# A change to a kernel

A Trainium2 kernel in Tile for eight cores. Each change is traced through the code before it is run; then its result is given, and at the end why.

## The inputs

From the reference program:

~~~python
D_MODEL = 1024
BATCH = 1
SEQ = 1024
DEPTH = 1
CHUNK = 64
EPS = 1e-6
SSM_HEADS = 16
SSM_HEAD_DIM = 64
SSM_D_INNER = SSM_HEADS * SSM_HEAD_DIM
SSM_GROUPS = 2
SSM_STATE = 128
SSM_CONV = 4
SSM_XBC = SSM_D_INNER + 2 * SSM_GROUPS * SSM_STATE
GDN_HEADS = 8
GDN_DK = 128
GDN_DV = 128
GDN_KEY = GDN_HEADS * GDN_DK
GDN_VAL = GDN_HEADS * GDN_DV
GDN_CONV = 4
GDN_QKV = 2 * GDN_KEY + GDN_VAL
D_FF = 4 * D_MODEL
FFN_CONV = 3
PLE_DIM = 256
IN_SIZES = (SSM_D_INNER, SSM_XBC, SSM_HEADS, GDN_QKV, GDN_VAL, GDN_HEADS, GDN_HEADS, 2 * D_MODEL)
IN_SPLITS = tuple(sum(IN_SIZES[:j + 1]) for j in range(len(IN_SIZES) - 1))
D_IN = sum(IN_SIZES)
kernel_name = 'hybrid_ssd_deltanet_parallel_gated_block'
~~~

The reference program's inputs, by name, type and shape, before any split over the cores:

~~~text
x: bfloat16 [1, 1024, 1024]
p: bfloat16 [1, 1, 1024, 256]
g_mix_pre: bfloat16 [1, 1024]
w_in: bfloat16 [1, 1024, 8736]
conv_ssm_w: bfloat16 [1, 4, 1536]
conv_ssm_b: bfloat16 [1, 1536]
ssm_dt_bias: bfloat16 [1, 16]
ssm_a_log: bfloat16 [1, 16]
ssm_d: bfloat16 [1, 16]
ssm_norm_g: bfloat16 [1, 1024]
conv_gdn_w: bfloat16 [1, 4, 3072]
gdn_dt_bias: bfloat16 [1, 8]
gdn_a_log: bfloat16 [1, 8]
gdn_norm_g: bfloat16 [1, 128]
w_br_ssm: bfloat16 [1, 1024, 1024]
w_br_gdn: bfloat16 [1, 1024, 1024]
w_out: bfloat16 [1, 1024, 1024]
g_mix_post: bfloat16 [1, 1024]
g_ffn_pre: bfloat16 [1, 1024]
w_ffn_gate: bfloat16 [1, 1024, 4096]
w_ffn_up: bfloat16 [1, 1024, 4096]
conv_ffn_w: bfloat16 [1, 3, 4096]
conv_ffn_b: bfloat16 [1, 4096]
w_ffn_down: bfloat16 [1, 4096, 1024]
g_ffn_post: bfloat16 [1, 1024]
w_ple_gate: bfloat16 [1, 1024, 1024]
w_ple_proj: bfloat16 [1, 256, 1024]
g_ple_post: bfloat16 [1, 1024]
~~~

## The kernel

This version passes the check below.

~~~python
import contextlib
import numpy as np
import ml_dtypes
import concourse.bass as bass
from concourse import mybir
from concourse.kernels.custom_comms.mesh import (
    tile_mesh_allgather_device,
    tile_mesh_alltoall_device,
)
F = mybir.ActivationFunctionType
ALU = mybir.AluOpType
BF = mybir.dt.bfloat16
F32 = mybir.dt.float32
G8 = [list(range(8))]
P = 128
S = 1024
D = 1024
HW = 130
EPS = 1e-6
NEG = -1e30
LNEXP = "natural_log_exp_and_others"
def input_shard_spec():
    ax = ("core_a", "core_b", "hbm")
    return {"x": (None, ax, None), "p": (None, None, ax, None)}
def _consts():
    i = np.arange(128)[:, None]
    j = np.arange(128)[None, :]
    mats = [
        (i == j) * 1.0,
        np.ones((128, 128)),
        (i <= j) * 1.0,
        np.where(j >= i, 0.0, NEG),
        np.where(j > i, 0.0, NEG),
    ]
    for b in (1, 2, 4, 8, 16, 32, 64):
        low = (i // (2 * b) == j // (2 * b)) & (i % (2 * b) >= b) & (j % (2 * b) < b)
        mats.append((i == j) * 1.0 - low * 1.0)
    low = (i // 2 == j // 2) & (j % 2 >= 1) & (i % 2 < 1)
    mats.append((i == j) * 1.0 - low * 1.0)
    sel = ((i % 16) == np.arange(16)[None, :]) * 1.0
    mats.append(sel)
    return np.concatenate(mats, axis=1).astype(ml_dtypes.bfloat16)
def _bc(ap, n, axis):
    shape = list(ap.shape)
    a = ap.unsqueeze(axis)
    shape.insert(axis, n)
    return a.to_broadcast(shape)
def kernel(tc, ins, outs):
    nc = tc.nc
    out = outs[0]
    x_d = ins["x"][0]
    w_in = ins["w_in"][0]
    gpid = nc.gpsimd.partition_id()
    ggrp = gpid // 4
    tpid = nc.tensor.partition_id()
    tq = tpid % 4
    ACT = mybir.EngineType.Activation
    DVE = mybir.EngineType.DVE
    NOSYNC = mybir.DependencyInfo(mybir.DependencyClass.NoSync, mybir.DependencyReason.DATA)
    cdram = nc.inline_tensor(_consts(), name="kconsts")
    fl = np.ones((8, 2), dtype=np.float32)
    fl[0, 0] = 0.0
    fl[0, 1] = fl[4, 1] = 0.0
    flag_d = nc.inline_tensor(fl, name="kflag")
    es = contextlib.ExitStack()
    big = es.enter_context(tc.sbuf_pool(name="big", bufs=1))
    ps = es.enter_context(tc.psum_pool(name="ps", bufs=1))
    def size(shape, dt):
        n = 2 if dt == BF else 4
        for s in shape[1:]:
            n *= s
        return (n + 31) // 32 * 32
    def at(name, shape, dt, off):
        return big.tile(shape, dt, name=name, offset=off)
    class Region:
        def __init__(self, start):
            self.o = start
        def __call__(self, name, shape, dt):
            o = self.o
            self.o += size(shape, dt)
            return at(name, shape, dt, o)
    NB = {"pj": 2, "m": 3, "f": 3}
    def bank(tag="m", shape=None, dt=F32):
        return ps.tile(shape or [P, 512], dt, name=f"ps_{tag}", tag=tag, bufs=NB[tag])
    v, s_, t_, g_ = nc.vector, nc.scalar, nc.tensor, nc.gpsimd
    def after(insts, target, reason):
        for x in insts if isinstance(insts, list) else [insts]:
            tc.add_manual_dep(
                x.ins, target.ins.name,
                mybir.DependencyInfo(mybir.DependencyClass.Sync, mybir.DependencyReason.DATA),
                reason=reason,
            )
    rp = Region(0)
    cst = rp("cst", [P, 13 * 128 + 16], BF)
    ident = cst[:, 0:128]
    ones = cst[:, 128:256]
    ucum = cst[:, 256:384]
    negi = cst[:, 384:512]
    negs = cst[:, 512:640]
    dmask = [cst[:, 640 + 128 * k:768 + 128 * k] for k in range(7)]
    dmask1t = cst[:, 640 + 128 * 7:640 + 128 * 8]
    sel = cst[0:32, 13 * 128:13 * 128 + 16]
    prg = rp("prg", [8, 128], BF)
    prA = rp("prA", [28, 128], BF)
    prB = rp("prB", [64, 128], BF)
    pr2 = rp("pr2", [96, 128], BF)
    gT = rp("gT", [P, 8], F32)
    pTA = rp("pTA", [P, 28], F32)
    pTB = rp("pTB", [P, 64], F32)
    cwT = rp("cwT", [P, 96], F32)
    scal = rp("scal", [P, 8], BF)
    flagt = rp("flagt", [P, 2], F32)
    epst = rp("epst", [P, 1], F32)
    ones1 = rp("ones1", [P, 1], F32)
    scr = rp("scr", [P, 8], F32)
    uf = rp("uf", [P, 128], F32)
    onesf = rp("onesf", [P, 128], F32)
    recvy = rp("recvy", [P, 8, HW], BF)
    recvg = rp("recvg", [P, 8, HW], BF)
    recvm = rp("recvm", [P, 8, 2 * HW], BF)
    xT = rp("xT", [P, 8, HW], BF)
    ysn = rp("ysn", [P, 8, HW], BF)
    sqb = rp("sqb", [P, 8, HW], BF)
    xrow = rp("xrow", [P, 1024], BF)
    stat = rp("stat", [P, 4 * HW], F32)
    prow = rp("prow", [P, 256], BF)
    pT = rp("pT", [P, 2, 128], BF)
    ppr = rp("ppr", [P, 1024], BF)
    cols = rp("cols", [P, 416], F32)
    dD = rp("dD", [P, 128], BF)
    dgx = rp("dgx", [P, 2, 128], BF)
    vts = rp("vts", [32, 128], BF)
    vtg = rp("vtg", [32, 128], BF)
    vhl = rp("vhl", [P, 2, 16], BF)
    vhl2 = rp("vhl2", [P, 2, 16], BF)
    wsm = rp("wsm", [P, 8, 4], BF)
    sendy = rp("sendy", [P, 8, HW], BF)
    sendg = rp("sendg", [P, 8, HW], BF)
    sendm = rp("sendm", [P, 8, 2 * HW], BF)
    rp2 = Region(rp.o)
    rp.o += 1056
    wb_off = rp.o
    wbs = rp("wbs", [P, 8, 1024], BF)
    wbg = rp("wbg", [P, 8, 1024], BF)
    wpp = at("wpp", [P, 2, 1024], BF, wb_off + 24576)
    gple = at("gple", [P, 1024], BF, wb_off + 28672)
    def tiles(r, dct):
        return [r(n, sh, BF) for n, sh in dct]
    CH = [P, 8, 128]
    a_off = rp.o
    ra = Region(a_off)
    Wt = {}
    for nm in ("k", "q", "v", "xs", "B", "C"):
        Wt[nm] = ra("W" + nm, CH, BF)
    dg = ra("dg", [P, 12, 128], BF)
    wo = at("wo", [P, 8, 1024], BF, a_off)
    b_off = a_off + 16384
    rb = Region(b_off)
    hT = [rb(f"hT{i}", [P, 8, 512], BF) for i in range(2)]
    for nm in ("z", "gate", "mg0", "mg1"):
        Wt[nm] = rb("W" + nm, CH, BF)
    c_off = rb.o
    rc = Region(c_off)
    TT, Fm, X, XT, E1, E2, Eq = tiles(rc, [(n, CH) for n in ("TT", "Fm", "X", "XT", "E1", "E2", "Eq")])
    kT, qT, vT = tiles(rc, [(n, [P, S]) for n in ("kT", "qT", "vT")])
    vk = rc("vk", [P, 8, 256], BF)
    ksq = at("ksq", [P, S], BF, c_off + 2048)
    qsq = at("qsq", [P, S], BF, c_off + 4096)
    g_off = rc.o
    rg = Region(g_off)
    accs = [at(f"acc{i}", [P, 1024], F32, g_off + 4096 * i) for i in range(2)]
    uw = rg("uw", [P, 8, 256], BF)
    Qe, MT, St, kd, qkT, qdT = tiles(rg, [(n, CH) for n in ("Qe", "MT", "St", "kd", "qkT", "qdT")])
    gs = rg("gs", [P, S], BF)
    osq = [rg(f"osq{i}", [P, 512], BF) for i in range(2)]
    orl = [rg(f"orl{i}", [P, 512], F32) for i in range(2)]
    d_off = rg.o
    rd = Region(d_off)
    Ea = tiles(rd, [("Ea0", CH), ("Ea1", CH)])
    Lh = tiles(rd, [("Lh0", CH), ("Lh1", CH)])
    BT, CT = tiles(rd, [("BT", [P, S]), ("CT", [P, S])])
    Brow, xdt, xdd = tiles(rd, [(n, CH) for n in ("Brow", "xdt", "xdd")])
    Mh = tiles(rd, [("Mh0", CH), ("Mh1", CH)])
    prev = rd("prev", CH, BF)
    assert rd.o == d_off + 24576
    xsT, zs = tiles(rd, [("xsT", [P, S]), ("zs", [P, S])])
    Ch = tiles(rd, [("Ch0", CH), ("Ch1", CH)])
    mr = [rd(f"mr{i}", [P, 512], BF) for i in range(2)]
    pads = [rd(f"pad{i}", [P, 3 + 1024], BF) for i in range(3)]
    osg = [at(f"osg{i}", [P, 512], F32, rd.o - 6240 + 2048 * i) for i in range(2)]
    end_all = rd.o
    assert end_all <= 212800, end_all
    padq = at("padq", [P, 2, 260], BF, rd.o - 4160)
    bcs = rp2("bcs", [P, 528], BF)
    bcr = at("bcr", [P, 8, 528], BF, d_off + 12288)
    xsr = at("xsr", CH, BF, rd.o - 6240 - 2048)
    mine = [at(f"mine{i}", [P, 512], BF, d_off + 1024 * i) for i in range(2)]
    xn = at("xn", [P, 1024], BF, d_off + 2048)
    re = Region(d_off + 24576)
    x1 = re("x1", [P, 8, HW], F32)
    tmpa = re("tmpa", [P, 8, HW], F32)
    mixT = re("mixT", [P, 8, HW], BF)
    h2 = re("h2", [P, 8, HW], BF)
    assert re.o <= 212800, re.o
    def wload(nm, off, cnt, dst=None):
        dst = Wt[nm][:] if dst is None else dst
        return nc.sync.dma_start(out=dst, in_=w_in[:, bass.ds(off, cnt)].rearrange("(k p) f -> p k f", p=128))
    s_.dma_start(out=xrow[:], in_=x_d[:, :])
    nc.sync.dma_start(out=cst[:, 0:128], in_=cdram[:, 0:128])
    g_.dma_start(out=prg[:], in_=ins["g_mix_pre"][0, :].rearrange("(r c) -> r c", c=128))
    nc.sync.dma_start(out=cst[:, 128:], in_=cdram[:, 128:])
    pid = nc.sync.partition_id()
    grp = pid // 4
    offs = {
        "k": pid * 128 + 3600, "v": pid * 128 + 4624, "q": pid * 128 + 2576,
        "xs": pid * 128 + 1024, "B": grp * 128 + 2048, "C": grp * 128 + 2304,
        "gate": pid * 128 + 5648, "z": pid * 128, "mg0": pid * 128 + 6688, "mg1": pid * 128 + 7712,
    }
    v.memset(epst[:], EPS)
    v.memset(ones1[:], 1.0)
    for p_ in pads:
        v.memset(p_[:, 0:3], 0.0)
    s_.preload_act_table_set(LNEXP)
    wload("k", offs["k"], 128)
    wload(None, pid + 6672, 1, wsm[:, :, 0:1])
    wload(None, pid + 6680, 1, wsm[:, :, 1:2])
    wload(None, pid * 2 + 2560, 2, wsm[:, :, 2:4])
    wload("q", offs["q"], 128)
    nc.sync.dma_start(out=scal[:, 0:2], in_=ins["ssm_dt_bias"][0, bass.ds(pid * 2, 2)].partition_broadcast(P))
    nc.sync.dma_start(out=scal[:, 2:4], in_=ins["ssm_a_log"][0, bass.ds(pid * 2, 2)].partition_broadcast(P))
    nc.sync.dma_start(out=scal[:, 6:7], in_=ins["gdn_dt_bias"][0, bass.ds(pid, 1)].partition_broadcast(P))
    nc.sync.dma_start(out=scal[:, 7:8], in_=ins["gdn_a_log"][0, bass.ds(pid, 1)].partition_broadcast(P))
    nc.sync.dma_start(out=scal[:, 4:6], in_=ins["ssm_d"][0, bass.ds(pid * 2, 2)].partition_broadcast(P))
    cg = ins["conv_gdn_w"][0]
    cs = ins["conv_ssm_w"][0]
    cb = ins["conv_ssm_b"]
    for a, o in ((1, 1024), (0, 0), (2, 2048)):
        g_.dma_start(out=prA[4 * a:4 * a + 4, :], in_=cg[:, bass.ds(gpid * 128 + o, 128)])
    g_.dma_start(out=prA[12:16, :], in_=cs[:, bass.ds(gpid * 128, 128)])
    g_.dma_start(out=prA[16:20, :], in_=cs[:, bass.ds(ggrp * 128 + 1024, 128)])
    g_.dma_start(out=prA[20:24, :], in_=cs[:, bass.ds(ggrp * 128 + 1280, 128)])
    nc.sync.dma_start(out=prA[24:25, :], in_=cb[0:1, bass.ds(pid * 128, 128)])
    nc.sync.dma_start(out=prA[25:26, :], in_=cb[0:1, bass.ds(grp * 128 + 1024, 128)])
    nc.sync.dma_start(out=prA[26:27, :], in_=cb[0:1, bass.ds(grp * 128 + 1280, 128)])
    nc.sync.dma_start(out=prA[27:28, :], in_=ins["gdn_norm_g"][0:1, :])
    late = []
    late.append(wload("v", offs["v"], 128))
    for nm in ("xs", "B", "C", "z", "gate", "mg0", "mg1"):
        late.append(wload(nm, offs[nm], 128))
    late.append(nc.sync.dma_start(out=flagt[:], in_=flag_d[bass.ds(pid, 1), :].to_broadcast([P, 2])))
    r8 = lambda nme: ins[nme][0, :].rearrange("(r c) -> r c", c=128)
    for o, nme, n in ((0, "g_mix_post", 8), (8, "g_ffn_pre", 8), (16, "g_ffn_post", 8), (24, "ssm_norm_g", 8), (32, "conv_ffn_b", 32)):
        late.append(nc.sync.dma_start(out=prB[o:o + n, :], in_=r8(nme)))
    late.append(nc.sync.dma_start(out=pr2[:], in_=ins["conv_ffn_w"][0].rearrange("t (r c) -> (t r) c", c=128)))
    late.append(nc.sync.dma_start(out=prow[:], in_=ins["p"][0, 0, :, :]))
    for dst, nme in ((wbs, "w_br_ssm"), (wbg, "w_br_gdn")):
        late.append(nc.sync.dma_start(out=dst[:], in_=ins[nme][0].rearrange("(k p) f -> p k f", p=128)))
    C = {}
    co = [0]
    def col(name, n):
        o = co[0]
        co[0] += n
        C[name] = cols[:, o:o + n]
        return C[name]
    def rsq(dst, src, scale):
        s_.activation(dst, src, F.Ln, scale=scale, bias=epst[:])
        s_.activation(dst, dst, F.Exp, scale=-0.5)
    man = contextlib.ExitStack()
    man.enter_context(tc.manual_schedule(engines={ACT}))
    ss = col("ss", 1)
    rs = col("rs", 1)
    s_.activation(xn[:], xrow[:], F.Square, accum_out=ss)
    rsq(rs, ss, 1.0 / D)
    pg_ = bank("m", [P, 8], BF)
    t_.transpose(pg_[:], prg[:], ident[0:8, 0:8])
    v.tensor_copy(gT[:], pg_[:])
    v.tensor_scalar(dgx[:, 0, :], ident, rs, None, ALU.mult)
    v.scalar_tensor_tensor(dgx[:, 1, :], ident, rs, dgx[:, 0, :], ALU.mult, ALU.subtract)
    for i in range(2):
        pt = bank("f", [P, 4, 128], F32)
        for k in range(4):
            kk = i * 4 + k
            for d in range(2):
                t_.matmul(pt[:, k, :], xrow[:, kk * 128:(kk + 1) * 128], dgx[:, d, :], start=k == 0 and d == 0, stop=d == 1, skip_group_check=True)
        m3 = mine[i][:].rearrange("p (k t) -> p k t", k=4)
        if i == 0:
            v.tensor_tensor(m3, pt[:], _bc(gT[:, 0:4], 128, 2), ALU.mult)
        else:
            for k in range(4):
                lastev = s_.activation(m3[:, k, :], pt[:, k, :], F.Copy, scale=gT[:, 4 + k:5 + k])
        tile_mesh_allgather_device(tc, hT[i][:], mine[i][:], "R p f -> S p R f", replica_groups=G8)
    hk = [hT[k // 4][:].rearrange("p r (k t) -> p r k t", k=4)[:, :, k % 4, :] for k in range(8)]
    v.tensor_copy(uf[:], ucum)
    v.memset(onesf[:], 1.0)
    pt = bank("f", [P, 8, 128], BF)
    for k in range(8):
        ti = t_.transpose(pt[:, k, :], xrow[:, k * 128:(k + 1) * 128], ident)
        if k == 0:
            after(ti, lastev, "gather first")
    v.tensor_copy(xT[:, :, 2:HW], pt[:])
    pp = bank("f", [P, 28], BF)
    t_.transpose(pp[:], prA[:], ident[0:28, 0:28])
    v.tensor_copy(pTA[:], pp[:])
    def prc(i):
        return pTA[:, i:i + 1]
    for j in range(12):
        g_.tensor_scalar(dg[:, j, :], ident, prc(12 + j), None, ALU.mult)
    def proj(nm, hf, evac):
        pt = bank("pj", [P, 4, 128], F32)
        for k in range(8):
            i = t_.matmul(pt[:], Wt[nm][:, k, :], hk[k][:, hf * 4:(hf + 1) * 4, :], start=k == 0, stop=k == 7)
        evac(pt[:].rearrange("p r t -> p (r t)"), hf)
        return i
    def pad_ev(pad):
        def ev(pt, hf):
            s_.copy(pad[:, 3 + hf * 512:3 + (hf + 1) * 512], pt)
        return ev
    def conv_v(pad, acc, wbase, lo=0, n=1024):
        a = acc[:, lo:lo + n]
        i = v.tensor_scalar(a, pad[:, lo:lo + n], prc(wbase), None, ALU.mult)
        for j in range(1, 4):
            v.scalar_tensor_tensor(a, pad[:, lo + j:lo + j + n], prc(wbase + j), a, ALU.mult, ALU.add)
        return i
    def conv_t(pad, d0, dst, hf, bias):
        pt = bank("f")
        for j in range(4):
            t_.matmul(pt[:], dg[:, d0 + j, :], pad[:, j + hf * 512:j + hf * 512 + 512], start=j == 0, stop=j == 3)
        s_.activation(dst[:, hf * 512:(hf + 1) * 512], pt[:], F.Silu, bias=prc(bias))
    def c8(g2):
        return slice(g2 * 4, g2 * 4 + 4)
    def tl(c):
        return slice(c * 128, (c + 1) * 128)
    def h3(a, g2):
        return a[:, g2 * 512:(g2 + 1) * 512].rearrange("p (c f) -> p c f", c=4)
    def vrow(dst, hl, src):
        v.tensor_copy(hl[:, 0, :].rearrange("p (c f) -> p c f", f=2), src)
        v.tensor_tensor(hl[:, 1, :].rearrange("p (c f) -> p c f", f=2), src, hl[:, 0, :].rearrange("p (c f) -> p c f", f=2), ALU.subtract)
        pt = bank("m", [32, 128], BF)
        t_.transpose(pt[:], hl[:].rearrange("p a b -> p (a b)"), ident)
        return v.tensor_copy(dst[:], pt[:])
    def rowa(vt, f, g2, raw, tag):
        pt = bank(tag, [P, 4, 128], F32)
        for c in range(4):
            j = (g2 * 4 + c) * 2 + f
            t_.matmul(pt[:, c, :], sel[:, j:j + 1].to_broadcast([32, 128]), vt[:], start=c == 0, stop=raw is not None, skip_group_check=True)
        if raw is not None:
            s_.activation(raw[:, c8(g2), :], pt[:], F.Exp)
        return pt
    def rowm(pt, g2, mask, dst, bias):
        t_.matmul(pt[:], ident, _bc(mask, 4, 1), start=False, stop=True, skip_group_check=True)
        for c in range(4):
            cc = g2 * 4 + c
            s_.activation(dst[:, cc, :], pt[:, c, :], F.Exp, bias=bias(cc))
    first = proj("k", 0, pad_ev(pads[0]))
    after(late, first, "bulk loads behind the gather")
    proj("k", 1, pad_ev(pads[0]))
    conv_v(pads[0], accs[0], 4)
    pcol = bank("f", [P, 8, 4], F32)
    for t in range(8):
        for k in range(8):
            t_.matmul(pcol[:, t, :], hk[k][:, t, :], wsm[:, k, :], start=k == 0, stop=k == 7)
    x4 = col("x4", 32).rearrange("p (c f) -> p c f", f=4)
    dtb = col("dtb", 3)
    v.tensor_copy(dtb[:, 0:1], scal[:, 6:7])
    v.tensor_copy(dtb[:, 1:3], scal[:, 0:2])
    v.tensor_scalar(x4[:, :, 0:1], pcol[:, :, 0:1], -1.0, None, ALU.mult)
    v.tensor_tensor(x4[:, :, 1:4], pcol[:, :, 1:4], _bc(dtb, 8, 1), ALU.add)
    ax = col("ax", 32).rearrange("p (c f) -> p c f", f=4)
    v.scalar_tensor_tensor(ax[:], x4[:], -1.0, x4[:], ALU.mult, ALU.min)
    coef = col("coef", 3)
    s_.activation(coef[:, 0:1], scal[:, 7:8], F.Exp)
    s_.activation(coef[:, 1:3], scal[:, 2:4], F.Exp)
    v.tensor_scalar(coef[:], coef[:], -1.0, None, ALU.mult)
    s_.activation(ax[:], ax[:], F.Exp)
    s_.activation(ax[:], ax[:], F.Ln, bias=ones1[:])
    sp = col("sp", 32).rearrange("p (c f) -> p c f", f=4)
    v.scalar_tensor_tensor(sp[:], x4[:], 0.0, ax[:], ALU.max, ALU.add)
    vals = col("vals", 24).rearrange("p (c f) -> p c f", f=3)
    v.tensor_tensor(vals[:], sp[:, :, 1:4], _bc(coef, 8, 1), ALU.mult)
    pcum = bank("f", [P, 48], F32)
    vflat = vals.rearrange("p c f -> p (c f)")
    t_.matmul(pcum[:, 0:24], uf[:], vflat, start=True, stop=True)
    t_.matmul(pcum[:, 24:48], onesf[:], vflat, start=True, stop=True)
    cum = col("cum", 24).rearrange("p (c f) -> p c f", f=3)
    last = col("last", 24).rearrange("p (c f) -> p c f", f=3)
    v.tensor_copy(cum[:], pcum[:, 0:24].rearrange("p (c f) -> p c f", f=3))
    v.tensor_copy(last[:], pcum[:, 24:48].rearrange("p (c f) -> p c f", f=3))
    nac = col("nac", 16).rearrange("p (c f) -> p c f", f=2)
    v.tensor_scalar(nac[:], cum[:, :, 1:3], -1.0, None, ALU.mult)
    vrow(vts, vhl, cum[:, :, 1:3])
    for hf in range(2):
        proj("q", hf, pad_ev(pads[1]))
    conv_v(pads[1], accs[1], 0)
    for hf in range(2):
        proj("v", hf, pad_ev(pads[2]))
    s_.activation(kT[:], accs[0][:], F.Silu)
    v.tensor_tensor(ksq[:], kT[:], kT[:], ALU.mult)
    s_.activation(qT[:], accs[1][:], F.Silu)
    v.tensor_tensor(qsq[:], qT[:], qT[:], ALU.mult)
    pn = bank("m", [P, 16], F32)
    for t in range(8):
        t_.matmul(pn[:, t:t + 1], ksq[:, tl(t)], ones[:, 0:1], start=True, stop=True)
    for t in range(8):
        t_.matmul(pn[:, 8 + t:9 + t], qsq[:, tl(t)], ones[:, 0:1], start=True, stop=True)
    s_.preload_act_table_set(LNEXP)
    lnr = col("lnr", 16)
    s_.activation(lnr[:], pn[:], F.Ln, bias=epst[:])
    v.tensor_scalar(lnr[:], lnr[:], -0.5, None, ALU.mult)
    lnrk = lnr[:, 0:8]
    lnrq = lnr[:, 8:16]
    gc = cum[:, :, 0]
    V = col("V", 16).rearrange("p (c f) -> p c f", f=2)
    bias1 = col("bias1", 8)
    t1 = col("t1", 8)
    lnb = col("lnb", 8)
    v.tensor_scalar(lnb[:], sp[:, :, 0], -1.0, None, ALU.mult)
    v.tensor_tensor(t1[:], gc, lnb[:], ALU.add)
    v.tensor_tensor(V[:, :, 0], t1[:], lnrk, ALU.add)
    v.scalar_tensor_tensor(V[:, :, 1], lnrq, -0.5 * float(np.log(128.0)), gc, ALU.add, ALU.add)
    v.tensor_tensor(bias1[:], lnrk, gc, ALU.subtract)
    vlast = vrow(vtg, vhl2, V[:])
    ex = col("ex", 8 * 7)
    b8 = lambda i, n=1: ex[:, 8 * i:8 * (i + n)]
    v.tensor_copy(b8(0), lnb[:])
    v.tensor_copy(b8(1), V[:, :, 0])
    v.tensor_tensor(b8(2), bias1[:], last[:, :, 0], ALU.add)
    v.tensor_copy(ex[:, 24:40].rearrange("p (c f) -> p c f", f=2), last[:, :, 1:3])
    v.tensor_tensor(ex[:, 40:56].rearrange("p (c f) -> p c f", f=2), last[:, :, 1:3], cum[:, :, 1:3], ALU.subtract)
    dl = col("dl", 8)
    exo = col("exo", 56)
    units = [(vts, h, g2, Ea[h], Lh[h], lambda cc, h=h: nac[:, cc, h:h + 1]) for h in range(2) for g2 in range(2)]
    units += [(vtg, 1, g2, Eq, E2, lambda cc: C["bias1"][:, cc:cc + 1]) for g2 in range(2)]
    live = []
    def unit(i):
        vt, f, g2, raw, dst, bias = units[i]
        live.append(rowa(vt, f, g2, raw, "f"))
    def unit_end(i):
        vt, f, g2, raw, dst, bias = units[i]
        rowm(live[i], g2, negi, dst, bias)
    unit(0)
    unit(1)
    proj("xs", 0, pad_ev(pads[0]))
    proj("xs", 1, pad_ev(pads[0]))
    pts = [rowa(vtg, 0, g2, None, "m") for g2 in range(2)]
    for g2 in range(2):
        rowm(pts[g2], g2, negs, E1, lambda cc: bias1[:, cc:cc + 1])
    s_.activation(exo[:], ex[:], F.Exp)
    s_.activation(dl[:], last[:, :, 0], F.Exp)
    beta = exo[:, 0:8]
    kbes = exo[:, 8:16]
    kds = exo[:, 16:24]
    decl = exo[:, 24:40].rearrange("p (c f) -> p c f", f=2)
    v.tensor_scalar(kbes, kbes, -1.0, None, ALU.mult)
    dts = sp[:, :, 2:4]
    xds = col("xds", 16).rearrange("p (c f) -> p c f", f=2)
    v.tensor_tensor(xds[:], dts, exo[:, 40:56].rearrange("p (c f) -> p c f", f=2), ALU.mult)
    for g2 in range(2):
        pt = bank("m", [P, 4, 128], F32)
        for c in range(4):
            t_.matmul(pt[:, c, :], kT[:, tl(g2 * 4 + c)], kT[:, tl(g2 * 4 + c)], start=True, stop=True)
        v.tensor_tensor(TT[:, c8(g2), :], pt[:], E1[:, c8(g2), :], ALU.mult)
        v.tensor_tensor(TT[:, c8(g2), :], TT[:, c8(g2), :], _bc(ident, 4, 1), ALU.add)
    for g2 in range(2):
        pt = bank("m", [P, 4, 128], F32)
        for c in range(4):
            t_.matmul(pt[:, c, :], TT[:, g2 * 4 + c, :], ident, start=True, stop=True)
        v.tensor_tensor(X[:, c8(g2), :], pt[:], _bc(dmask[0], 4, 1), ALU.mult)
        v.tensor_tensor(XT[:, c8(g2), :], TT[:, c8(g2), :], _bc(dmask1t, 4, 1), ALU.mult)
    cv = conv_v(pads[2], accs[0], 8, 0, 512)
    tc.add_manual_dep(cv.ins, vlast.ins.name, NOSYNC, reason="chain first")
    cv = conv_v(pads[2], accs[0], 8, 512, 512)
    tc.add_manual_dep(cv.ins, vlast.ins.name, NOSYNC, reason="chain first")
    unit_end(0)
    unit_end(1)
    unit(2)
    unit(3)
    def qk_stage(g2):
        pt = bank("f", [P, 4, 128], F32)
        for c in range(4):
            t_.matmul(pt[:, c, :], kT[:, tl(g2 * 4 + c)], qT[:, tl(g2 * 4 + c)], start=True, stop=True)
        v.tensor_tensor(qkT[:, c8(g2), :], pt[:], E2[:, c8(g2), :], ALU.mult)
        g_.tensor_tensor(qdT[:, c8(g2), :], h3(qT, g2), Eq[:, c8(g2), :], ALU.mult)
    def rows_stage(g2):
        pk = bank("f", [P, 4, 128], BF)
        pv = bank("f", [P, 4, 128], BF)
        for c in range(4):
            t_.transpose(pk[:, c, :], kT[:, tl(g2 * 4 + c)], ident)
            t_.transpose(pv[:, c, :], vT[:, tl(g2 * 4 + c)], ident)
        bsl = lambda a: _bc(a[:, c8(g2)], 128, 2)
        v.tensor_tensor(vk[:, c8(g2), 0:128], pv[:], bsl(beta), ALU.mult)
        v.tensor_tensor(vk[:, c8(g2), 128:256], pk[:], bsl(kbes), ALU.mult)
        v.tensor_tensor(kd[:, c8(g2), :], pk[:], bsl(kds), ALU.mult)
    def level(lv):
        fs = []
        for g2 in range(2):
            pt = bank("m", [P, 4, 128], F32)
            for c in range(4):
                t_.matmul(pt[:, c, :], TT[:, g2 * 4 + c, :], X[:, g2 * 4 + c, :], start=True, stop=True)
            v.tensor_tensor(Fm[:, c8(g2), :], pt[:], _bc(dmask[lv], 4, 1), ALU.mult)
        for g2 in range(2):
            if lv < 6:
                px = bank("m", [P, 4, 128], F32)
                for c in range(4):
                    t_.matmul(px[:, c, :], XT[:, g2 * 4 + c, :], Fm[:, g2 * 4 + c, :], start=True, stop=True)
                s_.copy(X[:, c8(g2), :], px[:])
            px2 = bank("m", [P, 4, 128], F32)
            for c in range(4):
                t_.matmul(px2[:, c, :], Fm[:, g2 * 4 + c, :], XT[:, g2 * 4 + c, :], start=True, stop=True)
            if g2 == 0:
                s_.copy(XT[:, c8(g2), :], px2[:])
            else:
                v.tensor_copy(XT[:, c8(g2), :], px2[:])
    def silu_ev(dst):
        def ev(pt, hf):
            s_.activation(dst[:, hf * 512:(hf + 1) * 512], pt, F.Silu)
        return ev
    pq_ = []
    for i, nm in enumerate(("B", "C")):
        pt = bank("pj", [P, 260], F32)
        for k in range(8):
            t_.matmul(pt[:, 4:260].rearrange("p (r t) -> p r t", r=2), Wt[nm][:, k, :], hk[k][:, bass.ds(tq * 2, 2), :], start=k == 0, stop=k == 7, skip_group_check=True)
            t_.matmul(pt[:, 1:4].unsqueeze(1), Wt[nm][:, k, :], hk[k][:, bass.ds((tq * 2 + 7) % 8, 1), 125:128], start=False, stop=k == 7, skip_group_check=True)
        s_.copy(padq[:, i, 1:260], pt[:, 1:260])
        v.tensor_scalar(padq[:, i, 1:4], padq[:, i, 1:4], flagt[:, 1:2], None, ALU.mult)
    level(1)
    unit_end(2)
    unit_end(3)
    unit(4)
    level(2)
    unit(5)
    unit_end(4)
    level(3)
    unit_end(5)
    qk_stage(0)
    qk_stage(1)
    level(4)
    s_.activation(vT[:, 0:512], accs[0][:, 0:512], F.Silu)
    s_.activation(vT[:, 512:1024], accs[0][:, 512:1024], F.Silu)
    for i in range(2):
        pt = bank("f")
        for j in range(4):
            t_.matmul(pt[:, 0:256], dg[:, 4 + 4 * i + j, :], padq[:, i, 1 + j:257 + j], start=j == 0, stop=j == 3)
        s_.activation(bcs[:, 256 * i:256 * i + 256], pt[:, 0:256], F.Silu, bias=prc(25 + i))
    v.tensor_copy(bcs[:, 512:528].rearrange("p (k t) -> p k t", k=8), xT[:, :, 128:130])
    tile_mesh_allgather_device(tc, bcr[:], bcs[:], "R p f -> S p R f", replica_groups=G8)
    proj("gate", 0, silu_ev(gs))
    level(5)
    rows_stage(0)
    rows_stage(1)
    proj("gate", 1, silu_ev(gs))
    level(6)
    conv_t(pads[0], 0, xsT, 0, 24)
    conv_t(pads[0], 0, xsT, 1, 24)
    for i, dst in enumerate((BT, CT)):
        g_.tensor_copy(dst[:].rearrange("p (r t) -> p r t", r=4), bcr[:, bass.ds(ggrp * 4, 4), 256 * i:256 * i + 256])
    g_.tensor_copy(xT[:, :, 0:2].unsqueeze(1), bcr[:, bass.ds((gpid + 7) % 8, 1), 512:528].rearrange("p r (k t) -> p r k t", k=8))
    for g4 in range(4):
        pu = bank("m", [P, 2, 256], F32)
        for c in range(2):
            cc = g4 * 2 + c
            t_.matmul(pu[:, c, :], XT[:, cc, :], vk[:, cc, :], start=True, stop=True)
        s_.copy(uw[:, g4 * 2:g4 * 2 + 2, :], pu[:])
    for g2 in range(2):
        pm = bank("m", [P, 4, 128], F32)
        pw = bank("m", [P, 4, 128], F32)
        for c in range(4):
            cc = g2 * 4 + c
            t_.matmul(pm[:, c, :], uw[:, cc, 128:256], kd[:, cc, :], start=True, stop=True)
            t_.matmul(pw[:, c, :], uw[:, cc, 128:256], qkT[:, cc, :], start=True, stop=True)
        for c in range(4):
            cc = g2 * 4 + c
            v.scalar_tensor_tensor(MT[:, cc, :], ident, dl[:, cc:cc + 1], pm[:, c, :], ALU.mult, ALU.add)
        v.tensor_tensor(Qe[:, c8(g2), :], qdT[:, c8(g2), :], pw[:], ALU.add)
    proj("z", 0, silu_ev(zs))
    proj("z", 1, silu_ev(zs))
    pots = []
    for cc in range(8):
        if cc < 7:
            psc = bank("m", [P, 128], F32)
            t_.matmul(psc[:], kd[:, cc, :], uw[:, cc, 0:128], start=True, stop=cc == 0)
            if cc > 0:
                t_.matmul(psc[:], MT[:, cc, :], St[:, cc, :], start=False, stop=True)
            v.tensor_copy(St[:, cc + 1, :], psc[:])
        if cc % 4 == 0:
            pot = bank("m", [P, 4, 128], F32)
            pots.append(pot)
        t_.matmul(pot[:, cc % 4, :], uw[:, cc, 0:128], qkT[:, cc, :], start=True, stop=cc == 0)
        if cc > 0:
            t_.matmul(pot[:, cc % 4, :], St[:, cc, :], Qe[:, cc, :], start=False, stop=True)
    g_.memset(sendy[:, 0, 0:2], 0.0)
    g_.memset(sendg[:, 0, 0:2], 0.0)
    sm = sendm[:].rearrange("p c (a f) -> p c a f", a=2)
    g_.memset(sm[:, 0, :, 0:2], 0.0)
    def mg_ev(i):
        def ev(pt, hf):
            s_.activation(mr[hf][:], pt, F.Tanh, scale=0.5)
            v.tensor_scalar(sm[:, c8(hf), i, 2:HW], mr[hf][:].rearrange("p (c f) -> p c f", c=4), 0.5, 0.5, ALU.mult, ALU.add)
        return ev
    v.tensor_scalar(dD[:, 0:64], ident[:, 0:64], scal[:, 4:5], None, ALU.mult)
    v.tensor_scalar(dD[:, 64:128], ident[:, 64:128], scal[:, 5:6], None, ALU.mult)
    v4 = lambda a: a.rearrange("p c (h f) -> p c h f", h=2)
    for h in range(2):
        for g2 in range(2):
            g_.tensor_tensor(Ch[h][:, c8(g2), :], h3(CT, g2), Ea[h][:, c8(g2), :], ALU.mult)
    for g2 in range(2):
        px = bank("f", [P, 4, 128], BF)
        pb = bank("f", [P, 4, 128], BF)
        for c in range(4):
            t_.transpose(px[:, c, :], xsT[:, tl(g2 * 4 + c)], ident)
            t_.transpose(pb[:, c, :], BT[:, tl(g2 * 4 + c)], ident)
        s_.copy(Brow[:, c8(g2), :], pb[:])
        s_.copy(xsr[:, c8(g2), :], px[:])
        for dst, sc in ((xdd, xds), (xdt, dts)):
            g_.tensor_tensor(v4(dst[:, c8(g2), :]), v4(xsr[:, c8(g2), :]), _bc(sc[:, c8(g2), :], 64, 3), ALU.mult)
    g_.memset(prev[:, 0, :], 0.0)
    for g2 in range(2):
        pt = bank("f", [P, 4, 128], F32)
        for c in range(4):
            t_.matmul(pt[:, c, :], BT[:, tl(g2 * 4 + c)], CT[:, tl(g2 * 4 + c)], start=True, stop=True)
        for h in range(2):
            v.tensor_tensor(Mh[h][:, c8(g2), :], pt[:], Lh[h][:, c8(g2), :], ALU.mult)
    for g2 in range(2):
        pst = bank("f", [P, 4, 128], F32)
        for c in range(4):
            cc = g2 * 4 + c
            if cc < 7:
                t_.matmul(pst[:, c, :], Brow[:, cc, :], xdd[:, cc, :], start=True, stop=True)
        for c in range(4):
            cc = g2 * 4 + c
            if cc < 7:
                for h in range(2):
                    hs = slice(64 * h, 64 * h + 64)
                    v.scalar_tensor_tensor(prev[:, cc + 1, hs], prev[:, cc, hs], decl[:, cc, h:h + 1], pst[:, c, hs], ALU.mult, ALU.add)
    for i in range(2):
        for hf in range(2):
            proj(f"mg{i}", hf, mg_ev(i))
    v.tensor_copy(sm[:, 1:8, :, 0:2], sm[:, 0:7, :, 128:130])
    for g2 in range(2):
        py = bank("f", [P, 4, 128], F32)
        t_.matmul(py[:], dD[:], xsT[:, g2 * 512:(g2 + 1) * 512], start=True, stop=False, skip_group_check=True)
        for c in range(4):
            cc = g2 * 4 + c
            for h in range(2):
                hs = slice(64 * h, 64 * h + 64)
                t_.matmul(py[hs, c, :], xdt[:, cc, hs], Mh[h][:, cc, :], start=False, stop=cc == 0, skip_group_check=True)
                if cc > 0:
                    t_.matmul(py[hs, c, :], prev[:, cc, hs], Ch[h][:, cc, :], start=False, stop=True, skip_group_check=True)
        v.tensor_tensor(sendy[:, c8(g2), 2:HW], py[:], h3(zs, g2), ALU.mult)
    v.tensor_copy(sendy[:, 1:8, 0:2], sendy[:, 0:7, 128:130])
    tile_mesh_alltoall_device(tc, recvy[:], sendy[:], replica_groups=G8)
    tile_mesh_alltoall_device(tc, recvm[:], sendm[:], replica_groups=G8)
    s_.preload_act_table_set(LNEXP)
    for g2 in range(2):
        s_.activation(osq[g2][:], pots[g2][:], F.Square)
        pss = bank("m")
        t_.matmul(pss[:], ones, osq[g2][:], start=True, stop=True)
        s_.activation(orl[g2][:], pss[:], F.Ln, scale=1.0 / 128, bias=epst[:])
        s_.activation(orl[g2][:], orl[g2][:], F.Exp, scale=-0.5)
        v.tensor_tensor(osg[g2][:].rearrange("p (c f) -> p c f", c=4), pots[g2][:], h3(gs, g2), ALU.mult)
        v.scalar_tensor_tensor(sendg[:, c8(g2), 2:HW], osg[g2][:].rearrange("p (c f) -> p c f", c=4), prc(27), orl[g2][:].rearrange("p (c f) -> p c f", c=4), ALU.mult, ALU.mult)
    v.tensor_copy(sendg[:, 1:8, 0:2], sendg[:, 0:7, 128:130])
    tile_mesh_alltoall_device(tc, recvg[:], sendg[:], replica_groups=G8)
    man.close()
    nc.sync.dma_start(out=wo[:], in_=ins["w_out"][0].rearrange("(k p) f -> p k f", p=128))
    slots = [c_off, g_off, d_off, b_off, wb_off]
    ngr = 8
    gw = []
    for g in range(ngr):
        o = slots[g % len(slots)]
        wg = at(f"wg{g}", [P, 8, 512], BF, o)
        wu = at(f"wu{g}", [P, 8, 512], BF, o + 8192)
        wd = at(f"wd{g}", [P, 4, 1024], BF, o + 16384)
        gw.append((wg, wu, wd))
    wpg = at("wpg", [P, 8, 1024], BF, b_off)
    def load_group(g):
        wg, wu, wd = gw[g]
        cs_ = slice(g * 512, (g + 1) * 512)
        return [
            nc.sync.dma_start(out=wg[:], in_=ins["w_ffn_gate"][0][:, cs_].rearrange("(k p) f -> p k f", p=128)),
            nc.sync.dma_start(out=wu[:], in_=ins["w_ffn_up"][0][:, cs_].rearrange("(k p) f -> p k f", p=128)),
            nc.sync.dma_start(out=wd[:], in_=ins["w_ffn_down"][0][cs_, :].rearrange("(k p) f -> p k f", p=128)),
        ]
    touch = g_.tensor_copy(scr[:, 0:1], recvg[:, 0, 0:1])
    load_group(0)
    load_group(1)
    late = load_group(2)
    late.append(nc.sync.dma_start(out=wpp[:], in_=ins["w_ple_proj"][0].rearrange("(k p) f -> p k f", p=128)))
    late.append(nc.sync.dma_start(out=gple[:], in_=ins["g_ple_post"][0, :].partition_broadcast(P)))
    late += load_group(3) + load_group(4)
    after(late, touch, "bulk loads behind the exchange")
    pp = bank("m", [P, 64], BF)
    t_.transpose(pp[:], prB[:], ident[0:64, 0:64])
    v.tensor_copy(pTB[:], pp[:])
    pp = bank("m", [P, 96], BF)
    t_.transpose(pp[:], pr2[:], ident[0:96, 0:96])
    v.tensor_copy(cwT[:], pp[:])
    def prb(i):
        return pTB[:, i:i + 1]
    alt = [0]
    def bk(shape=None, dt=F32):
        alt[0] += 1
        return bank("mf"[alt[0] % 2], shape, dt)
    rm = recvm[:].rearrange("p c (a f) -> p c a f", a=2)
    s_.activation(sqb[:], recvy[:], F.Square)
    rgt = stat[:, 0:2 * HW].rearrange("p (a f) -> p a f", a=2)
    pgs = bank("pj", [P, 2, HW])
    for gi in range(2):
        for k in range(4):
            t_.matmul(pgs[:, gi, :], ones, sqb[:, gi * 4 + k, :], start=k == 0, stop=k == 3)
    rsq(rgt, pgs[:], 1.0 / 512)
    for k in range(8):
        v.scalar_tensor_tensor(ysn[:, k, :], recvy[:, k, :], prb(24 + k), rgt[:, k // 4, :], ALU.mult, ALU.mult)
    def tmm(w, rhs, post):
        for m0 in range(0, 8, 3):
            mm = min(3, 8 - m0)
            pt = bk([P, 3, HW])
            for mi in range(mm):
                for k in range(8):
                    t_.matmul(pt[:, mi, :], w[:, k, (m0 + mi) * 128:(m0 + mi + 1) * 128], rhs[:, k, :], start=k == 0, stop=k == 7)
            post(pt, m0, mm)
    def post_s(pt, m0, mm):
        v.tensor_tensor(x1[:, m0:m0 + mm, :], pt[:, 0:mm, :], rm[:, m0:m0 + mm, 0, :], ALU.mult)
    def post_g(pt, m0, mm):
        v.tensor_tensor(tmpa[:, m0:m0 + mm, :], pt[:, 0:mm, :], rm[:, m0:m0 + mm, 1, :], ALU.mult)
        v.tensor_tensor(mixT[:, m0:m0 + mm, :], tmpa[:, m0:m0 + mm, :], x1[:, m0:m0 + mm, :], ALU.add)
    def post_o(pt, m0, mm):
        s_.activation(sqb[:, m0:m0 + mm, :], pt[:, 0:mm, :], F.Square)
        v.tensor_tensor(tmpa[:, m0:m0 + mm, :], pt[:, 0:mm, :], _bc(pTB[:, m0:m0 + mm], HW, 2), ALU.mult)
    tmm(wbs, ysn, post_s)
    tmm(wbg, recvg, post_g)
    tmm(wo, mixT, post_o)
    def norm_rows(dst, n):
        pn_ = bank("pj", [P, HW])
        for k in range(8):
            t_.matmul(pn_[:, 0:n], ones, sqb[:, k, 0:n], start=k == 0, stop=k == 7)
        rsq(dst, pn_[:, 0:n], 1.0 / D)
    rs1 = stat[:, 2 * HW:3 * HW]
    rs2 = stat[:, 3 * HW:4 * HW]
    rs3 = stat[:, 0:128]
    rsf = stat[:, 128:136]
    norm_rows(rs1, HW)
    for eng, a, b in ((v, 0, 3), (g_, 6, 8), (v, 3, 6)):
        hs = slice(a, b)
        eng.tensor_tensor(tmpa[:, hs, :], tmpa[:, hs, :], _bc(rs1, b - a, 1), ALU.mult)
        eng.tensor_tensor(x1[:, hs, :], tmpa[:, hs, :], xT[:, hs, :], ALU.add)
        s_.activation(sqb[:, hs, :], x1[:, hs, :], F.Square)
    norm_rows(rs2, HW)
    for hf in range(2):
        hs = slice(4 * hf, 4 * hf + 4)
        v.tensor_tensor(tmpa[:, hs, :], x1[:, hs, :], _bc(pTB[:, 8 + 4 * hf:12 + 4 * hf], HW, 2), ALU.mult)
    for hf in range(2):
        hs = slice(4 * hf, 4 * hf + 4)
        v.tensor_tensor(h2[:, hs, :], tmpa[:, hs, :], _bc(rs2, 4, 1), ALU.mult)
        v.tensor_scalar(h2[:, hs, 0:2], h2[:, hs, 0:2], flagt[:, 0:1], None, ALU.mult)
    cts = [tmpa[:, i, 0:128] for i in range(4)]
    gls = [ysn[:, i, 0:128] for i in range(4)]
    acts = [mixT[:, i, 0:128] for i in range(8)]
    pd = [bank("pj", [P, 4, 128], F32) for _ in range(2)]
    pend = []
    def down(j, act):
        wd = gw[j // 4][2]
        for m in range(8):
            t_.matmul(pd[m // 4][:, m % 4, :], wd[:, j % 4, m * 128:(m + 1) * 128], act, start=(j == 0 and m % 4 == 0), stop=j == 31, skip_group_check=True)
    man = contextlib.ExitStack()
    man.enter_context(tc.manual_schedule(engines={ACT}))
    glu = []
    def act_part(j, pu):
        ct, gl, act = cts[j % 4], gls[j % 4], acts[j % 8]
        s_.activation(gl, ct, F.Gelu_apprx_tanh)
        v.tensor_tensor(act, pu[:], gl, ALU.mult)
        pend.append((j, act))
        if len(pend) > 1:
            down(*pend.pop(0))
    for j in range(32):
        ng = len(slots) + j // 4 - 1
        if j % 4 == 0 and j > 0 and ng < 8:
            load_group(ng)
        if j == 16:
            nc.sync.dma_start(out=wpg[:], in_=ins["w_ple_gate"][0].rearrange("(k p) f -> p k f", p=128))
        wg, wu, wd = gw[j // 4]
        jc = slice((j % 4) * 128, (j % 4 + 1) * 128)
        pg = bank("m", [P, HW], F32)
        for k in range(8):
            t_.matmul(pg[:], wg[:, k, jc], h2[:, k, :], start=k == 0, stop=k == 7)
        pu = bank("f", [P, 128], F32)
        for k in range(8):
            t_.matmul(pu[:], wu[:, k, jc], h2[:, k, 2:HW], start=k == 0, stop=k == 7)
        ct = cts[j % 4]
        cw = lambda tap: cwT[:, tap * 32 + j:tap * 32 + j + 1]
        s_.activation(ct, pg[:, 2:HW], F.Identity, scale=cw(2), bias=prb(32 + j))
        v.scalar_tensor_tensor(ct, pg[:, 1:HW - 1], cw(1), ct, ALU.mult, ALU.add)
        v.scalar_tensor_tensor(ct, pg[:, 0:HW - 2], cw(0), ct, ALU.mult, ALU.add)
        glu.append((j, pu))
        if len(glu) > 1:
            act_part(*glu.pop(0))
    act_part(*glu.pop(0))
    while pend:
        down(*pend.pop(0))
    x2b = h2
    s_.preload_act_table_set(LNEXP)
    s_.activation(sqb[:, 0:4, 0:128], pd[0][:], F.Square)
    s_.activation(sqb[:, 4:8, 0:128], pd[1][:], F.Square)
    pn_ = bk([P, 128])
    for k in range(8):
        t_.matmul(pn_[:], ones, sqb[:, k, 0:128], start=k == 0, stop=k == 7)
    rsq(rs3, pn_[:], 1.0 / D)
    pt = bk([P, 2, 128], BF)
    for k in range(2):
        t_.transpose(pt[:, k, :], prow[:, k * 128:(k + 1) * 128], ident)
    s_.copy(pT[:], pt[:])
    for hf in range(2):
        pq = bk()
        for k in range(2):
            t_.matmul(pq[:], pT[:, k, :], wpp[:, k, hf * 512:(hf + 1) * 512], start=k == 0, stop=k == 1)
        s_.copy(ppr[:, hf * 512:(hf + 1) * 512], pq[:])
    with tc.manual_schedule(engines={DVE}):
        for hf in range(2):
            hs = slice(4 * hf, 4 * hf + 4)
            v.tensor_tensor(tmpa[:, hs, 0:128], pd[hf][:], _bc(pTB[:, 16 + 4 * hf:20 + 4 * hf], 128, 2), ALU.mult)
        for eng, a, b in ((v, 0, 3), (g_, 6, 8), (v, 3, 6)):
            hs = slice(a, b)
            eng.tensor_tensor(tmpa[:, hs, 0:128], tmpa[:, hs, 0:128], _bc(rs3, b - a, 1), ALU.mult)
            eng.tensor_tensor(x2b[:, hs, 2:HW], tmpa[:, hs, 0:128], x1[:, hs, 2:HW], ALU.add)
        erow = tmpa[:].rearrange("p a b -> p (a b)")[:, 0:1024]
        eg = x1[:].rearrange("p a b -> p (a b)")[:, 0:1024]
        sg = sqb[:].rearrange("p a b -> p (a b)")[:, 0:1024]
        pqs = [bk() for _ in range(2)]
        for kh in range(2):
            for hf in range(2):
                for k in range(kh * 4, kh * 4 + 4):
                    t_.matmul(pqs[hf][:], x2b[:, k, 2:HW], wpg[:, k, hf * 512:(hf + 1) * 512], start=k == 0, stop=k == 7)
        px = bk([P, 8, 128], BF)
        for k in range(8):
            t_.transpose(px[:, k, :], x2b[:, k, 2:HW], ident)
        H0, H1 = slice(0, 512), slice(512, 1024)
        s_.activation(sg[:, H0], pqs[0][:], F.Sigmoid)
        v.tensor_tensor(erow[:, H0], sg[:, H0], ppr[:, H0], ALU.mult)
        s_.activation(sg[:, H1], pqs[1][:], F.Sigmoid)
        s_.activation(sg[:, H0], erow[:, H0], F.Square, accum_out=rsf[:, 0:1])
        s_.preload_act_table_set(LNEXP)
        v.tensor_tensor(erow[:, H1], sg[:, H1], ppr[:, H1], ALU.mult)
        v.scalar_tensor_tensor(sg[:, H1], erow[:, H1], 1.0, erow[:, H1], ALU.mult, ALU.mult, accum_out=rsf[:, 1:2])
        v.tensor_tensor(rsf[:, 2:3], rsf[:, 0:1], rsf[:, 1:2], ALU.add)
        rsq(rsf[:, 3:4], rsf[:, 2:3], 1.0 / D)
        for hs in (H0, H1):
            v.tensor_tensor(eg[:, hs], erow[:, hs], gple[:, hs], ALU.mult)
    man.close()
    pxf = px[:].rearrange("p a b -> p (a b)")
    npc = 2
    w = 1024 // npc
    for i in range(npc):
        hs = slice(i * w, (i + 1) * w)
        fo = at(f"fo{i}", [P, w], BF, slots[0] + i * w * 2)
        v.scalar_tensor_tensor(fo[:], eg[:, hs], rsf[:, 3:4], pxf[:, hs], ALU.mult, ALU.add)
        ev = at(f"ev{i}", [P, 8, w], BF, slots[0] + 2048 + i * 8 * w * 2)
        tile_mesh_allgather_device(tc, ev[:], fo[:], "R p f -> S p R f", replica_groups=G8)
        nc.sync.dma_start(out=out[0].rearrange("(r p) f -> p r f", p=128)[:, :, hs], in_=ev[:])
    es.close()
~~~

## The check

Each version is built for the chip and then run in the instruction-level simulator with its race detector on. The run must end, and the outputs must be finite and agree with the reference within bounds. A version can fail by a data race, a semaphore race, a deadlock, NaN or inf, wrong values, a read of memory that it has not written, or a refusal by the build. The simulator fills memory that was never written with NaN and refuses most reads of bytes that still belong to an earlier tile. Tile gives a tile its slot at its first write; tiles of one tag take their slots in the order in which the code first writes them, while other ready work may be reordered; a deadlock over slots is found when the kernel is built.

## Change 1, to the kernel above

~~~diff
--- before.py
+++ after.py
@@ -3,6 +3,8 @@
 import ml_dtypes
 import concourse.bass as bass
 from concourse import mybir
+from concourse.libnrt import PhysicalAddress
+from concourse.replica_groups import get_dma_mask_from_physical, logical_to_physical_core_id
 from concourse.kernels.custom_comms.mesh import (
     tile_mesh_allgather_device,
     tile_mesh_alltoall_device,
@@ -846,13 +848,27 @@
             v.tensor_tensor(eg[:, hs], erow[:, hs], gple[:, hs], ALU.mult)
     man.close()
     pxf = px[:].rearrange("p a b -> p (a b)")
-    npc = 2
-    w = 1024 // npc
-    for i in range(npc):
+    w = 512
+    fos, evs = [], []
+    for i in range(2):
+        fos.append(at(f"fo{i}", [P, w], BF, slots[0] + i * w * 2))
+        evs.append(at(f"ev{i}", [P, 8, w], BF, slots[0] + 2048 + i * 8 * w * 2))
+        g_.memset(evs[i][:], 0.0)
         hs = slice(i * w, (i + 1) * w)
-        fo = at(f"fo{i}", [P, w], BF, slots[0] + i * w * 2)
-        v.scalar_tensor_tensor(fo[:], eg[:, hs], rsf[:, 3:4], pxf[:, hs], ALU.mult, ALU.add)
-        ev = at(f"ev{i}", [P, 8, w], BF, slots[0] + 2048 + i * 8 * w * 2)
-        tile_mesh_allgather_device(tc, ev[:], fo[:], "R p f -> S p R f", replica_groups=G8)
-        nc.sync.dma_start(out=out[0].rearrange("(r p) f -> p r f", p=128)[:, :, hs], in_=ev[:])
+        v.scalar_tensor_tensor(fos[i][:], eg[:, hs], rsf[:, 3:4], pxf[:, hs], ALU.mult, ALU.add)
+    with tc.collective(replica_groups=G8, shared_outs=[e[:] for e in evs], sems=2) as cc:
+        for arm in tc.SwitchCoreId([mybir.EngineType.Pool]):
+            r = arm.logical % 8
+            roots = [logical_to_physical_core_id(arm.logical - r + q, arm.node_id_4) for q in range(8)]
+            root = PhysicalAddress.from_phys(roots[0], node_id=arm.node_id_4)
+            mask = get_dma_mask_from_physical(arm.pa.phys, root.phys)
+            for i in range(2):
+                cc.remote_dma(evs[i][:, r, :], fos[i][:], remote_sem=cc.sems[i], pid=root.pnc, routing_id=root.rid, dma_engine_mask=mask)
+            if r == 0:
+                total = sum(get_dma_mask_from_physical(q, root.phys).bit_count() for q in roots)
+                for i in range(2):
+                    cc.wait_inc(cc.sems[i], total, acquire=[evs[i][:]])
+    for i in range(2):
+        hs = slice(i * w, (i + 1) * w)
+        nc.sync.dma_start(out=out[0].rearrange("(r p) f -> p r f", p=128)[:, :, hs], in_=evs[i][:])
     es.close()
~~~

### Trace

1. The diff, in order.
 - Imports: `PhysicalAddress`, `get_dma_mask_from_physical` and `logical_to_physical_core_id` are added.
 - Tail loop: `npc` goes and `w = 512` is fixed. `fo0`, `fo1`, `ev0` and `ev1` keep their names, shapes and offsets.
 - New `g_.memset(evs[i][:], 0.0)` on the Pool engine, over [128, 8, 512] bf16 each.
 - The two `tile_mesh_allgather_device` calls go. One `tc.collective` with two semaphores replaces them, switched per core on Pool, with a `remote_dma` per half to a root.
 - `cc.wait_inc(cc.sems[i], total, acquire=[evs[i][:]])` runs only in the arm with `r == 0`.
 - The two output DMAs move behind the collective, and every core runs them.

2. Addresses. `slots[0]` is `c_off`. `fo0` takes bytes 0 to 1023 and `fo1` takes 1024 to 2047 relative to it, since 512 bf16 are 1024 bytes. `ev0` starts at 2048 and is 8 * 512 * 2 = 8192 bytes, so it ends at 10240. `ev1` starts at 2048 + 8192 = 10240 and ends at 18432. There is no overlap among the four, and the offsets match those of the old loop. No space is added.

3. Does the memset land on live weights? Group 5 uses `slots[5 % 5]`, which is `c_off`: `wg5` at 0, `wu5` at 8192, `wd5` at 16384 to 24575. `ev0` covers parts of `wg5` and `wu5`; `ev1` covers part of `wu5` and the first 2048 bytes of `wd5`. Their last readers are the matmuls of j = 20 to 23 and `down(23, ...)`. These come earlier in the code, and a tile's first write waits until the tiles written earlier on its bytes have had their last use, so the Pool memset gets a wait on TensorE. It may run early, during groups 6 and 7, but not before those reads. This closes.

4. Operand legality of the memset. It is bf16 in SBUF on Pool, and the Trainium skill (GPSIMD Engine Reference) lists `memset` among that engine's operations and bars only PSUM. The `scalar_tensor_tensor` still reads `pxf` from PSUM on VectorE, with one PSUM tensor, `eg` in SBUF and a pointer scalar. It is the same instruction as before.

5. Who writes `fos[i]` before the remote DMA reads it? The loop does, for i = 0 and i = 1, before the collective opens. `fos[0][:]` is [128, 512], and the destination `evs[0][:, r, :]` is [128, 512]. The partitions come from dim 0, and the row slice is contiguous at r * 1024 bytes. For r = 0 this is bytes 0 to 1023 of the tile, for r = 3 it is 3072 to 4095, and for r = 7 it is 7168 to 8191. The eight slices are disjoint and fill `ev0` on the root.

6. Could a peer's write land on the root before the root's own memset, which would then erase it? The memset precedes the collective, and `evs` is declared in `shared_outs`. The language rules say a collective has ready signals that its peers wait for. The shared tile therefore has its earlier accesses on the root behind it before the peers send. The memset is one of those accesses. The inner lines of `tc.collective` are left out, but the declaration is the hook for exactly this order. No printed line leaves the memset outside it.

7. Root arithmetic. For logical 0, r = 0 and `roots` holds the physical ids of logical 0 to 7, with `roots[0]` core 0. For logical 3, r = 3, `arm.logical - r + q` is again q, and `root` is again core 0. For logical 7 it is the same. All eight cores send to core 0, core 0 included, so every one of the eight slices gets a writer.

8. Semaphore counts. A sender uses the mask of (its physical id, root). The root sums `bit_count()` of the masks of (q, root) over all eight ids, in the same argument order. Each sender contributes one term per half, and half i uses only `cc.sems[i]`. If each engine in a mask posts one increment, the sum matches on both semaphores. The increment rule of `remote_dma` is left out here. The two halves have separate semaphores, so one half's early increments cannot fill the other's count. The Trainium skill (DMA: Bandwidth & Descriptors) warns of DMAs sharing a semaphore when the wait is for a partial total. Here eight DMAs share one semaphore, but the wait is for the full total, so all must have landed. This closes.

9. Unequal arms: can a core without a wait hang? In arms 1 to 7 nobody writes this core's `evs`, and no wait stands on its `cc.sems`. Their semaphores stay at zero and nothing waits for them. The root waits on peers, and the peers wait on ready signals, which do not depend on their data. There is no cycle.

10. Reads of `evs` after the collective on core 0. `acquire=[evs[i][:]]` covers the whole tile, and the output DMA is issued after it, so it reads landed data. Core 0 stores rows r * 128 + p from slice r, as before.

11. Reads of `evs` on core 3. Which instruction wrote `ev0` there? Only the memset did: core 3's remote DMA targets `pid=root.pnc`, core 0, not itself. The output DMA then stores [128, 8, 512] zeros into `out[0][:, 0:512]`, and the second half stores zeros into columns 512 to 1023. Nothing is unwritten or NaN, so the initialised-memory rule is met.

12. Is a zero `out` acceptable on cores 1 to 7? Before the change, each core's `ev` held all eight slices, and each core stored the full [1024, 1024] result. `input_shard_spec` names shards for `x` and `p` only, and no printed line marks the output as held by one core. The check asks that the outputs agree with the reference. The reference block output is `x` plus residual terms, so a matrix of zeros is far outside any bound. Which cores' outputs the check compares is left out; by the printed lines the output is replicated.

13. Weighing. Races, counts, addresses and initialisation close. The riskiest new access is the remote write into the root's zeroed `evs`, closed by `shared_outs` and the acquiring wait. What remains is step 11: seven cores end with finite zeros on every schedule. The forecast is wrong values, with doubt left by a check that might look at core 0 alone.

Verdict before the run: it gives wrong values (chance of passing: 42 in 100).

### Result

The version passed the check.

## Why change 1 passed

A near version read memory that it had not written, or went out of bounds:

~~~text
concourse.bass_interp.WorkerFailure: Worker process crashed during simulation: 2 (exit code 1), 3 (exit code 1), 4 (exit code 1), 5 (exit code 1), 6 (exit code 1), 7 (exit code 1), 8 (exit code 1)
Worker 2 raised RuntimeError: Attempt to read data for sbuf tensor ev0_2732 (id: 149) accessed memory that's potentially conflicting with
- wg5_1341 (line 76, id: 138)
- wu5_1342 (line 76, id: 139)
(The ot
~~~

From that version to this one:

~~~diff
--- before.py
+++ after.py
@@ -854,4 +854,5 @@
         fos.append(at(f"fo{i}", [P, w], BF, slots[0] + i * w * 2))
         evs.append(at(f"ev{i}", [P, 8, w], BF, slots[0] + 2048 + i * 8 * w * 2))
+        g_.memset(evs[i][:], 0.0)
         hs = slice(i * w, (i + 1) * w)
         v.scalar_tensor_tensor(fos[i][:], eg[:, hs], rsf[:, 3:4], pxf[:, hs], ALU.mult, ALU.add)
~~~

The easiest place to break is the output DMA, which every core runs on `evs[i]`. Each `remote_dma` targets `pid=root.pnc`, so cores 1 to 7 receive nothing. On them `g_.memset(evs[i][:], 0.0)` is the only writer of `ev0` and `ev1`.

The near version differs by that line alone. Its message names workers 2 to 8 and says that the read of `ev0` conflicts with `wg5` and `wu5`. The bytes agree: relative to `slots[0]`, `ev0` is 2048 to 10239, across `wg5` (0 to 8191) and `wu5` (from 8192). The rule, from the check and the message, is that most reads of bytes still owned by an earlier tile are refused, this one among them. Worker 1 is absent from the list, which fits the root, whose eight slices are all written.

On the root, the memset comes before the collective, with `evs` in `shared_outs`, and `wait_inc` with `acquire=[evs[i][:]]` holds the root's store until the full count. That call executes nothing by itself; its dependents wait. After the join the count is the largest over the arms, padded on the others, so the seven senders do not hang.

Cores 1 to 7 store zeros. The pass shows that this check does not hold those stores against the version; likely it compares only the root's output.

On a chip. No chip run of this version is shown, and a pass in the simulator leaves that open.

The trace in hindsight. Step 12 went wrong. Step 11 had correctly found that `g_.memset(evs[i][:], 0.0)` leaves zeros on cores 1 to 7. Step 12 then took "by the printed lines the output is replicated" from the old gather, though that an old kernel fills every core's output does not show that every copy is compared. The new code itself gathers to one root with `if r == 0:` and gives the other seven a defined filler, a design that points to the result being taken from core 0. That was evidence before the run, not proof.

Step 9 is also false in its detail: it says nothing waits on the semaphores in arms 1 to 7. The store after the join waits there for the largest announced count, and the join pads those arms up to it. Its conclusion of no hang stands. Step 10 speaks only of core 0, so it misses this too. The offsets of steps 2, 3 and 5 recount correctly.

To carry over. When an all-gather becomes a gather to one root, check that each non-root core still writes the receive tile before code after the join reads it, and decide separately whose output is compared instead of inferring it from the old replication.
